# A change to a kernel

A Trainium2 kernel in raw Bass for eight cores. Each change is traced through the code before it is run; then its result is given, and at the end why.

## The inputs

From the reference program:

~~~python
D_MODEL = 1024
BATCH = 8
SEQ = 2048
DEPTH = 2
DEC_BATCH = 128
DEC_SEQ = 1
PAST_LEN = 16384
PAGE_SIZE = 128
N_EVEN = (DEPTH + 1) // 2
N_ODD = DEPTH // 2
D_POOL = D_MODEL // 4
POOL_WINDOWS = (2, 4, 8, 16)
N_POOL_GROUPS = len(POOL_WINDOWS)
POOL_GROUP_DIM = D_POOL // N_POOL_GROUPS
POOL_BUF = max(POOL_WINDOWS) - 1
D_HGRN = D_MODEL - D_POOL
HGRN_HEAD_DIM = 128
N_HGRN_HEADS = D_HGRN // HGRN_HEAD_DIM
HGRN_CHUNK = 32
D_EVEN_IN = D_POOL + 4 * D_HGRN
D_CONV = D_MODEL
CONV_WIDTH = 3
CONV_BUF = CONV_WIDTH - 1
D_FF = 4 * D_MODEL
EPS = 1e-6
kernel_name = "pool_hgrn2_shortconv_hybrid_step"
def setup_inputs(seed: int = 0) -> dict:
    key = jax.random.key(seed)
    ks = jax.random.split(key, 20)
    f32 = jnp.float32
    def nrm(k, shape, scale):
        return jax.random.normal(k, shape, f32) * scale
    return {
        "x_prompt": nrm(ks[0], (BATCH, SEQ, D_MODEL), 1.0),
        "x_sample": nrm(ks[1], (DEC_BATCH, DEC_SEQ, D_MODEL), 1.0),
        "state_pool": nrm(ks[2], (N_EVEN, DEC_BATCH, POOL_BUF, D_POOL), 1.0),
        "state_hgrn": nrm(ks[3], (N_EVEN, DEC_BATCH, N_HGRN_HEADS, HGRN_HEAD_DIM, HGRN_HEAD_DIM), 0.5),
        "state_conv": nrm(ks[4], (N_ODD, DEC_BATCH, CONV_BUF, D_CONV), 0.5),
        "norm_mix": 1.0 + nrm(ks[5], (DEPTH, D_MODEL), 0.02),
        "norm_mlp": 1.0 + nrm(ks[6], (DEPTH, D_MODEL), 0.02),
        "norm_final": 1.0 + nrm(ks[7], (D_MODEL,), 0.02),
        "even_w_in": nrm(ks[8], (N_EVEN, D_MODEL, D_EVEN_IN), D_MODEL ** -0.5),
        "pool_w": nrm(ks[9], (N_EVEN, N_POOL_GROUPS, POOL_GROUP_DIM, POOL_GROUP_DIM), POOL_GROUP_DIM ** -0.5),
        "pool_scale": 0.5 + nrm(ks[10], (N_EVEN, D_POOL), 0.05),
        "hgrn_lb_logits": nrm(ks[11], (DEPTH + 1, D_HGRN), 0.1),
        "hgrn_gain": 1.0 + nrm(ks[12], (N_EVEN, D_HGRN), 0.02),
        "even_w_out": nrm(ks[13], (N_EVEN, D_MODEL, D_MODEL), D_MODEL ** -0.5),
        "odd_w_in": nrm(ks[14], (N_ODD, D_MODEL, 3 * D_CONV), D_MODEL ** -0.5),
        "conv_w": nrm(ks[15], (N_ODD, CONV_WIDTH, D_CONV), CONV_WIDTH ** -0.5),
        "odd_w_out": nrm(ks[16], (N_ODD, D_CONV, D_MODEL), D_CONV ** -0.5),
        "ff_w1": nrm(ks[17], (DEPTH, D_MODEL, D_FF), D_MODEL ** -0.5),
        "ff_w2": nrm(ks[18], (DEPTH, D_FF, D_MODEL), D_FF ** -0.5),
    }
~~~

## The kernel

This version passes the check below. Parts that the changes do not touch are left out, as marked.

~~~python
import numpy as np
import ml_dtypes
from contextlib import ExitStack
from collections import deque
import concourse.bass as bass
import concourse.mybir as mybir
from concourse.bass_utils import run_bass_kernel_spmd
F32 = mybir.dt.float32
BF16 = mybir.dt.bfloat16
AF = mybir.ActivationFunctionType
ALU = mybir.AluOpType
AX = mybir.AxisListType
NT = 2048
NSMP = 16
NTOK = NT + NSMP
EPS = 1e-6
NSLOT = 6
NPAGE = 27
PGW = 528
SAME_ENGINE_SYNC = True
EMBED_WAITS = True
U_HEAD = 0
U_POOL = 6
# ... lines 24 to 28 left out
NU = 51
class Buf:
    __slots__ = ("name", "w", "r", "wt", "rt")
    def __init__(self, name):
        self.name = name
        self.w = None
        self.r = {}
        self.wt = 0.0
        self.rt = 0.0
class DSem:
    def __init__(self, h):
        self.h = h
        self.count = 0
class Prog:
    ENG = ("sp", "act", "dve", "pool", "pe")
    def __init__(self):
        self.streams = {e: [] for e in self.ENG}
        self.seq = {e: 0 for e in self.ENG}
        self.waited = {e: {} for e in self.ENG}
        self.esem = {}
        self.dsems = []
# ... lines 50 to 58 left out
    def _waits(self, eng, reads, writes, extra=()):
# ... lines 60 to 62 left out
        def add(tok):
            if tok is None:
                return
            if tok[0] == "e":
                if tok[1] == eng and (eng == "pe" or not SAME_ENGINE_SYNC):
                    return
                k = ("e", tok[1])
            else:
                k = ("d", id(tok[1]))
            if self.waited[eng].get(k, 0) >= tok[2]:
                return
            if k not in need or need[k][2] < tok[2]:
                need[k] = tok
# ... lines 76 to 84 left out
        for k, tok in need.items():
            self.waited[eng][k] = tok[2]
            sem = self.esem[tok[1]] if tok[0] == "e" else tok[1].h
            out.append((sem, tok[2]))
# ... lines 89 to 99 left out
    def op(self, eng, fn, reads=(), writes=(), multi=False):
        waits = self._waits(eng, reads, writes)
        self.seq[eng] += 1
        tok = ("e", eng, self.seq[eng])
        self.streams[eng].append((waits, fn, "multi" if multi else True))
        self._mark(tok, reads, writes)
        return tok
    def dma(self, q, dsem, fns, reads=(), writes=()):
        extra = []
        if dsem.count > 0:
            extra.append(("d", dsem, dsem.count))
        waits = self._waits(q, reads, writes, extra)
        dsem.count += 16 * len(fns)
        tok = ("d", dsem, dsem.count)
        def run(eng, fns=fns, h=dsem.h):
            for f in fns:
                f(eng).then_inc(h, 16)
            return None
        self.streams[q].append((waits, run, False))
        self._mark(tok, reads, writes)
        return tok
class Op:
    __slots__ = ("eng", "fn", "reads", "writes", "multi", "dsem", "occ", "dur", "lat", "tab", "nbytes")
    def __init__(self, eng, fn, reads, writes, multi=False, dsem=None, occ=0.1, dur=0.1, lat=0.12, tab=None, nbytes=0):
        self.eng = eng
        self.fn = fn
        self.reads = Prog._flat(reads)
        self.writes = Prog._flat(writes)
        self.multi = multi
        self.dsem = dsem
        self.occ = occ
        self.dur = dur
        self.lat = lat
        self.tab = tab
        self.nbytes = nbytes
class Thread:
    __slots__ = ("gen", "prio", "name", "pend", "block", "done")
    def __init__(self, gen, prio, name):
        self.gen = gen
        self.prio = prio
        self.name = name
        self.pend = None
        self.block = None
        self.done = False
class Pool:
    def __init__(self, items):
        self.items = deque(items)
    def put(self, *xs):
# ... lines 148 to 168 stand in the diff
        for i in range(start, start + k):
            assert self.used[i]
            self.used[i] = False
# ... lines 172 to 177 stand in the diff
        self.free = {e: 0.0 for e in Prog.ENG}
        self.tab = None
        self.dma_free = 0.0
        self.threads = []
        self.ev = set()
    def spawn(self, gen, prio, name=""):
        th = Thread(gen, prio, name)
        self.threads.append(th)
        self.step(th, None)
# ... lines 187 to 199 left out
    def unblock(self):
        moved = True
        while moved:
            moved = False
            self.threads = [t for t in self.threads if not t.done]
            for th in sorted(self.threads, key=lambda t: t.prio):
# ... lines 206 to 220 left out
                else:
                    got = b[1].grab(b[2])
# ... lines 223 to 236 left out
    def commit(self, op, t):
# ... lines 238 to 241 left out
        if op.dsem is None:
# ... lines 243 to 245 left out
        else:
# ... lines 247 to 250 left out
            self.prog.dma(op.eng, op.dsem, op.fn, op.reads, op.writes)
# ... lines 252 to 255 left out
    def run(self):
        while True:
            self.unblock()
            best = None
            for th in self.threads:
                if th.pend is None:
                    continue
                for op in th.pend:
# ... lines 264 to 270 stand in the diff
                        best = (key, th, op, t)
            if best is None:
                live = [t.name for t in self.threads if not t.done]
                assert not live, ("stuck", live)
                return
            _, th, op, t = best
            self.commit(op, t)
            self.step(th, None)
def build():
# ... lines 280 to 284 left out
    xp = din("xp", [128, 8, NT])
# ... lines 286 to 296 left out
    nhp = dout("nhp", [6, 128, 128])
# ... lines 298 to 301 left out
    P = Prog()
    S = Sched(P)
    EV = S.ev
    with ExitStack() as es:
        E = es.enter_context
        def sb(name, shape, dt=F32):
            return E(nc.sbuf_tensor(name, shape, dt))
        x_sb = sb("x_sb", [128, 8, 1040])
        hT = sb("hT", [128, 8, NTOK], BF16)
        mixT = sb("mixT", [128, 8, NTOK], BF16)
        ring = sb("ring", [128, NSLOT, 4096], BF16)
        arena = sb("arena", [128, NPAGE * PGW])
        cst = sb("cst_s", [128, KC_COLS])
        cstb = sb("cstb_s", [128, 256], BF16)
        wblk = sb("wblk", [128, 2, 128], BF16)
# ... lines 317 to 323 stand in the diff
        pst = [E(nc.psum_tensor(f"pp{i}", [128, 512], F32)) for i in range(8)]
        identf = cst[:, 0:128]
        maskT = cst[:, 128:256]
        gcols = cst[:, 256:288]
# ... lines 328 to 332 left out
        gaincol = cst[:, 380:386]
        gfin = cst[:, 388:396]
        onesf = cst[:, 396:524]
        identb = cstb[:, 0:128]
        onesb = cstb[:, 128:256]
        for e in Prog.ENG:
            P.esem[e] = E(nc.semaphore(f"es_{e}"))
        def new_dsem(name):
            d = DSem(E(nc.semaphore(name)))
            P.dsems.append(d)
            return d
        ring_ds = [new_dsem(f"ds_ring{i}") for i in range(NSLOT)]
        xy_ds = [new_dsem(f"ds_xy{i}") for i in range(8)]
# ... lines 346 to 349 left out
        def misc():
            d = misc_ds[misc_ptr[0] % len(misc_ds)]
            misc_ptr[0] += 1
            return d
# ... lines 354 to 361 left out
        def bx(c, a, b):
            return [Bx_[c][i] for i in segs(XB, a, b)]
        def bh(c, a, b):
            return [Bh_[c][i] for i in segs(TB, a, b)]
        def bhall(a, b):
            return [x for c in range(8) for x in bh(c, a, b)]
        def bm(c, a, b):
            return [Bm_[c][i] for i in segs(TB, a, b)]
        B_ring = [Buf(f"ring{i}") for i in range(NSLOT)]
# ... lines 371 to 382 stand in the diff
        def ncols(ap):
            n = 1
            for d in list(ap.shape)[1:]:
                n *= int(d)
            return n
# ... lines 388 to 390 left out
        def ACT(out, in_, func, R, W, scale=1.0, bias=0.0, accum=None):
            def f(e):
                if accum is None:
                    return e.activation(out=out, in_=in_, func=func, bias=bias, scale=scale)
                return e.activation(out=out, in_=in_, func=func, bias=bias, scale=scale, accum_out=accum)
            d = 0.19 + ncols(out) / 1200.0
            if not isinstance(scale, float):
                d += 0.093
            if not isinstance(bias, float):
                d += 0.093
            if accum is not None:
                d += 0.19
            return Op("act", f, R, W, multi=accum is not None, occ=d - 0.07, dur=d, tab=TABS.get(func))
        def dcost(n, rate, over=0.16):
            return over + n / 960.0 / rate
# ... lines 406 to 411 stand in the diff
                if op1 is None:
                    return e.tensor_scalar(out=out, in0=in0, scalar1=s1, scalar2=None, op0=op0)
                return e.tensor_scalar(out=out, in0=in0, scalar1=s1, scalar2=s2, op0=op0, op1=op1)
            d = dcost(ncols(out), 2, 0.22)
            return Op(eng, f, R, W, occ=d, dur=d)
        def STT(out, in0, scalar, in1, op0, op1, R, W):
            d = dcost(ncols(out), 1, 0.21)
            return Op("dve", lambda e: e.scalar_tensor_tensor(out=out, in0=in0, scalar=scalar, in1=in1,
                                                              op0=op0, op1=op1), R, W, occ=d, dur=d)
        def CP(out, in_, R, W, eng="dve"):
            d = dcost(ncols(out), 1)
            return Op(eng, lambda e: e.tensor_copy(out=out, in_=in_), R, W, occ=d, dur=d)
        def MEMSET(ap, val, W, eng="dve"):
            d = dcost(ncols(ap), 1, 0.06)
            return Op(eng, lambda e: e.memset(ap, val), (), W, occ=d, dur=d)
        def SCAN(out, d0, d1, initial, R, W):
            d = 0.2 + ncols(out) / 480.0
            return Op("dve", lambda e: e.tensor_tensor_scan(out=out, data0=d0, data1=d1, initial=initial,
                                                            op0=ALU.add, op1=ALU.add), R, W, occ=d, dur=d)
        def MMG(mms, R, W, passes=1):
            def f(e):
                ins = None
                for (o, l, r, s, t) in mms:
                    ins = e.matmul(o, l, r, start=s, stop=t)
                return ins
            d = passes * sum(max(ncols(o) / 2400.0 + 0.0035, 0.03) for (o, l, r, s, t) in mms) + 0.01
            return Op("pe", f, R, W, multi=True, occ=d, dur=d, lat=0.22)
        def TRG(trs, R, W):
            def f(e):
                ins = None
                for (o, i, idn) in trs:
                    ins = e.transpose(out=o, in_=i, identity=idn)
                return ins
            d = sum(max(ncols(o) / 2400.0 + 0.01, 0.03) for (o, i, idn) in trs) + 0.01
            return Op("pe", f, R, W, multi=True, occ=d, dur=d, lat=0.22)
        def DMA(q, dsem, pairs, R, W, nbytes, **kw):
            fns = [(lambda e, o=o, i=i: e.dma_start(out=o, in_=i, **kw)) for (o, i) in pairs]
            return Op(q, fns, R, W, dsem=dsem, occ=0.55 * len(pairs), nbytes=nbytes)
        def pgf(p, n=512):
            return arena[:, p * PGW:p * PGW + n]
        def pgh(p, hi):
            return arena[:, p * PGW + 256 * hi:p * PGW + 256 * hi + 256].bitcast(BF16)
        def pgb(p, n=1):
# ... lines 455 to 461 stand in the diff
            return ("wait", keys)
        def TAKE(pool, n=1):
            return ("take", pool, n)
        def GRAB(*sizes):
            return ("grab", PAGES, list(sizes))
        loaded = {}
        unit_cols = {u: 4096 for u in range(NU)}
# ... lines 469 to 485 stand in the diff
            s = loaded.pop(key)
            RING.put(s)
            quota.put(0)
        def g_const():
            yield DMA("act", misc(), [(cst[:, :], cst_d), (cstb[:, :], cstb_d)], (), [B_const], nbytes=300000)
# ... lines 491 to 497 left out
            yield DMA("pool", new_dsem("ds_wblk"), [
# ... lines 499 to 506 left out
            yield TT(t[:, 0:6], lbl[:, 0:6], lbl[:, 6:12], ALU.add, [B_const], [B_tmpc])
            yield TT(t[:, 0:6], t[:, 0:6], lbl[:, 12:18], ALU.add, [B_const, B_tmpc], [B_tmpc])
            yield Op("dve", lambda e: e.reciprocal(out=tmpc[:, 6:12], in_=tmpc[:, 0:6]), [B_tmpc], [B_tmpc], occ=0.2, dur=0.2)
            yield TT(hcols[:, 0:6], lbl[:, 0:6], t[:, 6:12], ALU.mult, [B_const, B_tmpc], [B_hcols])
            yield TS(hcols[:, 6:12], hcols[:, 0:6], -1.0, ALU.mult, [B_hcols], [B_hcols], s2=1.0, op1=ALU.add)
# ... lines 512 to 518 stand in the diff
            sq = [(pgf(pS, N), pgb(pS)), (pgf(pT, N), pgb(pT))]
            for c in range(8):
                yield WAIT(("x", n, a, c))
                if c == 0:
                    yield ACT(acc, xap(c), AF.Square, xbf(c), BA_)
# ... lines 524 to 530 stand in the diff
            yield ACT(lt, bank(pk)[:, 0:N], AF.Ln, [B_ps[pk]], Bl, scale=1.0 / 1024, bias=EPS)
            PS.put(pk)
            yield ACT(rs, lt, AF.Exp, Bl, Br, scale=-0.5)
            PAGES.put(pA)
            PAGES.put(pS)
# ... lines 536 to 540 left out
            else:
                for c in range(8):
# ... lines 543 to 547 left out
                    pairs = [(yp[:, c, a:e], pgf(py, e - a))]
# ... lines 549 to 555 left out
        def xloc(half, a, b):
            o = 1024 * half
            return (lambda c: x_sb[:, c, a - o:b - o]), (lambda c: bx(c, a - o, b - o))
        def g_x0():
# ... lines 560 to 572 stand in the diff
                    yield WAIT(("hT", 0, 1024))
                ap = mixT[:, :, 1024:2048].bitcast(F32)
                for q in range(4):
                    yield DMA("sp", stg_ds[q], [(ap[:, 2 * q:2 * q + 2, :], xp[:, 2 * q:2 * q + 2, a:a + 512])], (),
# ... lines 577 to 583 stand in the diff
            xv, BX = pgf(pX, 128), pgb(pX)
            sv, BS = pgf(pS, 128), pgb(pS)
            st = pgf(pS, 384)
# ... lines 587 to 605 left out
        def g_x1r():
            yield WAIT(("op_done", 0, 1))
            (p,) = yield GRAB(1)
            yield DMA("sp", misc(), [(pgf(p, 128), xs)], (), pgb(p), nbytes=65536)
            xst["s"] = p
            for c in range(8):
                (p,) = yield GRAB(2)
# ... lines 613 to 737 stand in the diff
            pg = yield GRAB(4, 1, 1, 1, 1, 1)
            Shf = arena[:, pg[0] * PGW:pg[0] * PGW + 2048]
            Sh = Shf.rearrange("p (b v) -> p b v", v=128)
            BSh = [Buf(f"sh{h}_{g}") for g in range(4)]
# ... lines 742 to 809 left out
            PS.put(ko)
            yield STT(mixT[:, 2 + h, NT:NTOK], t1_s, gaincol[:, h:h + 1], sgT, ALU.mult, ALU.mult,
                      Bs + [B_const], bm(2 + h, NT, NTOK))
            EV.add(("mix", 2 + h, 4))
# ... lines 814 to 835 stand in the diff
            Bu, BA, BB = (pgb(pgs[i]) for i in range(3))
            dbf, Bd = pgh(pgs[3], 0), pgb(pgs[3])
            fx, Bfx = pgf(pgs[4])[:, 0:16], pgb(pgs[4])
            if c == 1:
                C_, BC = pgf(pgs[5], 528), pgb(pgs[5])
            else:
                C_, BC = B_, BB
            for t in (2 * half, 2 * half + 1):
                tk = slice(t * 512, (t + 1) * 512)
                yield WAIT(("hT", 0, t * 512))
                (ku,) = yield TAKE(PS)
                yield MMG([(bank(ku), ring[:, sl, kc * 256 + c * 128:kc * 256 + (c + 1) * 128], hT[:, kc, tk], kc == 0, kc == 7)
                           for kc in range(8)], [B_ring[sl]] + bhall(t * 512, t * 512 + 512), [B_ps[ku]])
                yield CP(ue[:, 0:16], pcar[:, c, :], [B_pcar[c]], Bu)
# ... lines 850 to 865 stand in the diff
                if t == 0:
                    for (lo, hi, sel) in ((0, 64, lo_), (64, 128, hi_)):
                        yield TT(fx[lo:hi, :], sel[lo:hi, 16:32], cfixw[lo:hi, c * 16:(c + 1) * 16], ALU.mult,
                                 [B_const] + BA + BB + BC, Bfx)
# ... lines 870 to 880 left out
        def g_pool_sample(sl):
            yield WAIT(("hT", 0, NT))
            Rw = [B_ring[sl]] + bhall(NT, NTOK)
# ... lines 884 to 909 left out
            for c in range(2):
                yield ACT(mixT[:, c, NT:NTOK], bank(ku)[:, c * 16:(c + 1) * 16], AF.Copy, [B_ps[ku], B_const], bm(c, NT, NTOK),
                          scale=pscale[:, c:c + 1])
# ... lines 913 to 918 left out
        def g_pools(half):
            key = ("P", half)
            yield WAIT(("ld", key), "const")
            sl = loaded[key]
            S.spawn(g_pool(half, 0, sl), 7, "pool0")
            yield WAIT(("poolc", half, 0))
            yield from g_pool(half, 1, sl)
# ... lines 926 to 932 stand in the diff
            out = [t for t in range(4) if t * 512 < b and t * 512 + 512 > a]
            return out + ([4] if b > NT else [])
        def g_add(half, c, a, b, pk, ev, src=None):
# ... lines 936 to 948 left out
        def g_outproj(half, layer, n):
            kA, kB = ("W", half, layer, 0), ("W", half, layer, 1)
            yield WAIT(("ld", kA), ("ld", kB))
            sl = (loaded[kA], loaded[kB])
            for (a, b) in DT[half]:
                if layer == 0:
                    yield WAIT(*[("mix", c, t) for c in range(8) for t in htiles(a, b)])
# ... lines 956 to 1044 left out
        def g_conv_chain(half, c):
# ... lines 1046 to 1083 left out
            if half == 1:
                csam["n"] = csam.get("n", 0) + 1
                if csam["n"] == 8:
                    yield DMA("sp", misc(), [(ncs, pgf(csam["new"], 256)), (ncp, ccar[:, :, :])], pgb(csam["new"]) + B_ccar, (),
                              nbytes=131072)
                    PAGES.put(csam["st"])
                    PAGES.put(csam["new"])
        def g_conv(half):
# ... lines 1092 to 1095 left out
            for c in range(8):
                key = ("C", half, c)
                yield WAIT(("ld", key))
                sl = loaded[key]
                S.spawn(g_conv_chain(half, c), 2, f"cchain{c}")
                for (a, b) in DT[half]:
                    yield WAIT(("hT", 2, a))
                    got = []
# ... lines 1104 to 1123 left out
        def dense_seq(half):
# ... lines 1125 to 1129 left out
            out += [(("C", half, c), U_CONV + c) for c in range(8)]
            out += [(("W", half, 1, i), U_OO + i) for i in range(2)]
            for s in range(8):
                out.append((("F1", half, 1, s), U_FF1 + 2 * s))
# ... lines 1134 to 1154 stand in the diff
        S.spawn(g_denses(), 20, "dense")
        def g_pools1():
            yield WAIT(("op0", 0))
            yield from g_pools(1)
        S.spawn(g_pools1(), 15, "pools1")
        S.run()
        final_waits = [(d.h, d.count) for d in P.dsems if d.count > 0]
        def make_body(name, final=False):
            def body(eng):
                for waits, fn, inc in P.streams[name]:
                    embed = None
                    if EMBED_WAITS and inc is True and waits:
                        embed = waits[-1]
                        waits = waits[:-1]
                    for sem, val in waits:
                        eng.wait_ge(sem, val)
# ... lines 1171 to 1173 left out
                    if inc:
                        ins.then_inc(P.esem[name], 1)
                if final:
                    for h_, v_ in final_waits:
                        eng.wait_ge(h_, v_)
# ... lines 1179 to 1203 left out
    for half in range(2):
# ... lines 1205 to 1215 left out
def kernel(x_prompt, x_sample, state_pool, state_hgrn, state_conv, norm_mix, norm_mlp, norm_final,
# ... lines 1217 to 1259 left out
        sl = slice(16 * c, 16 * (c + 1))
# ... lines 1261 to 1267 left out
    R = res.results
    S = lambda a: np.ascontiguousarray(a, dtype=np.float32)
# ... lines 1270 to 1281 left out
~~~

## The check

Each version is built for the chip and then run in the instruction-level simulator with its race detector on. The run must end, and the outputs must be finite and agree with the reference within bounds. A version can fail by a data race, a semaphore race, a deadlock, NaN or inf, wrong values, a read of memory that it has not written, or a refusal by the build. The simulator fills memory that was never written with NaN and refuses most reads of bytes that still belong to an earlier tile.

## Change 1, to the kernel above

~~~diff
--- before.py
+++ after.py
@@ -148,21 +148,29 @@
         for x in xs:
             self.items.append(x)
 class Pages:
-    def __init__(self, n):
+    def __init__(self, n, bufs):
         self.used = [False] * n
+        self.bufs = bufs
+    def age(self, i):
+        return max(max(b.wt, b.rt) for b in self.bufs[i])
     def grab(self, sizes):
         mark = list(self.used)
-        got = []
-        for k in sizes:
-            order = range(len(mark) - k + 1) if k == 1 else range(len(mark) - k, -1, -1)
-            for s in order:
-                if not any(mark[s:s + k]):
-                    break
-            else:
+        got = [None] * len(sizes)
+        for idx in sorted(range(len(sizes)), key=lambda i: -sizes[i]):
+            k = sizes[idx]
+            best = None
+            for s in range(len(mark) - k + 1):
+                if any(mark[s:s + k]):
+                    continue
+                key = (max(self.age(i) for i in range(s, s + k)), s)
+                if best is None or key < best:
+                    best = key
+            if best is None:
                 return None
+            s = best[1]
             for i in range(s, s + k):
                 mark[i] = True
-            got.append(s)
+            got[idx] = s
         self.used = mark
         return got
     def put(self, start, k=1):
@@ -172,6 +180,7 @@
 class Sched:
     PRIO_W = 0.006
     TAB = 1.3
+    TABW = 0.6
     DMA_RATE = {"sp": 200e3, "act": 200e3, "pool": 270e3}
     def __init__(self, prog):
         self.prog = prog
@@ -264,7 +273,7 @@
                     t = self.ready(op)
                     key = t + th.prio * self.PRIO_W
                     if op.tab is not None and op.tab != self.tab:
-                        key += self.TAB
+                        key += self.TABW
                     if len(th.pend) > 1:
                         key += op.dur * 0.5
                     if best is None or key < best[0]:
@@ -317,7 +326,7 @@
         hcols = sb("hcols", [128, 32])
         tmpc = sb("tmpc", [128, 20])
         zcol = sb("zcol", [128, 1])
-        gsm = sb("gsm", [128, 6, 16])
+        gsm = sb("gsm", [128, 6, 24])
         Vc = sb("Vc", [128, 6, 128])
         pcar = sb("pcar", [128, 2, 16])
         ccar = sb("ccar", [128, 8, 2])
@@ -371,12 +380,13 @@
         B_pg = [[Buf(f"pg{i}lo"), Buf(f"pg{i}hi")] for i in range(NPAGE)]
         B_ps = [Buf(f"ps{i}") for i in range(8)]
         B_const = Buf("const")
+        B_poolser = Buf("poolser")
         B_wblk = Buf("wblk")
         B_hcols = Buf("hcols")
         B_tmpc = Buf("tmpc")
         B_gM = [Buf(f"gM{i}") for i in range(6)]
-        B_gE = [Buf(f"gE{i}") for i in range(6)]
-        B_gC = [Buf(f"gC{i}") for i in range(6)]
+        B_gE = [[Buf(f"gE{i}_{k}") for k in range(2)] for i in range(6)]
+        B_gC = [[Buf(f"gC{i}_{k}") for k in range(2)] for i in range(6)]
         B_V = [Buf(f"V{i}") for i in range(6)]
         B_pcar = [Buf("pcar0"), Buf("pcar1")]
         B_ccar = [Buf(f"ccar{i}") for i in range(8)]
@@ -406,6 +416,9 @@
         def TT(out, in0, in1, op, R, W, eng="dve"):
             fast = out.dtype == BF16 and in0.dtype == BF16 and in1.dtype == BF16 and not (isps(in0) or isps(in1))
             d = dcost(ncols(out), 2 if fast else 1)
+            if eng == "pool":
+                d = 0.25 + ncols(out) / 480.0
+                W = list(W) + [B_poolser]
             return Op(eng, lambda e: e.tensor_tensor(out=out, in0=in0, in1=in1, op=op), R, W, occ=d, dur=d)
         def TS(out, in0, s1, op0, R, W, s2=None, op1=None, eng="dve"):
             def f(e):
@@ -455,7 +468,7 @@
             return [B_pg[i] for i in range(p, p + n)]
         PS = Pool(range(8))
         RING = Pool(range(NSLOT))
-        PAGES = Pages(NPAGE)
+        PAGES = Pages(NPAGE, B_pg)
         bank = lambda k: pst[k][:, :]
         bank_bf = lambda k: pst[k][:, :].bitcast(BF16)
         def WAIT(*keys):
@@ -469,17 +482,22 @@
         unit_cols[U_POOL] = 2048
         for c in range(8):
             unit_cols[U_CONV + c] = 3072
-        Q_HEAD = Pool(range(4))
+        Q_HEAD = Pool(range(NSLOT))
+        Q_HEAD1 = Pool(range(2))
         Q_DENSE = Pool(range(4))
-        def g_load(seq, quota):
+        def g_load(seq, quota, gates={}):
             for key, u in seq:
+                after_ = ()
+                if key in gates:
+                    yield WAIT(gates[key][0])
+                    after_ = gates[key][1]
                 yield TAKE(quota)
                 (s,) = yield TAKE(RING)
                 pairs = []
                 for c0 in range(0, unit_cols[u], 2048):
                     c1 = min(c0 + 2048, unit_cols[u])
                     pairs.append((ring[:, s, c0:c1], wst[u, :, c0:c1]))
-                yield DMA("pool", ring_ds[s], pairs, (), [B_ring[s]], nbytes=unit_cols[u] * 512)
+                yield DMA("pool", ring_ds[s], pairs, after_, [B_ring[s]], nbytes=unit_cols[u] * 512)
                 loaded[key] = s
                 EV.add(("ld", key))
         def release(key, quota):
@@ -512,7 +530,7 @@
             yield TS(hcols[:, 12:18], hcols[:, 6:12], -1.0, ALU.mult, [B_hcols], [B_hcols])
             EV.add("const")
         OML, NOML = 6, 12
-        def g_norm(n, a, b, xap, xbf, final=False):
+        def g_norm(n, a, b, xap, xbf, final=False, seng="dve"):
             N = b - a
             pA, pS, pT = yield GRAB(1, 1, 1)
             acc, BA_ = pgf(pA, N), pgb(pA)
@@ -524,7 +542,7 @@
                 else:
                     s_, Bs_ = sq[c % 2]
                     yield ACT(s_, xap(c), AF.Square, xbf(c), Bs_)
-                    yield TT(acc, acc, s_, ALU.add, BA_ + Bs_, BA_)
+                    yield TT(acc, acc, s_, ALU.add, BA_ + Bs_, BA_, eng=seng)
             (pk,) = yield TAKE(PS)
             yield MMG([(bank(pk)[:, 0:N], onesf, acc, True, True)], BA_ + [B_const], [B_ps[pk]], passes=4)
             (lt, Bl), (rs, Br) = sq
@@ -560,13 +578,17 @@
             for t in range(2):
                 a = t * 512
                 for q in range(4):
-                    yield DMA("sp", xy_ds[4 * t + q], [(x_sb[:, 2 * q:2 * q + 2, a:a + 512], xp[:, 2 * q:2 * q + 2, a:a + 512])], (),
+                    extra = [B_ring[loaded[("H", 0, 0)]]] if t == 1 and q == 0 else []
+                    yield DMA("sp", xy_ds[4 * t + q], [(x_sb[:, 2 * q:2 * q + 2, a:a + 512], xp[:, 2 * q:2 * q + 2, a:a + 512])], extra,
                               bx(2 * q, a, a + 512) + bx(2 * q + 1, a, a + 512), nbytes=524288)
                     EV.add(("x", 0, a, 2 * q))
                     EV.add(("x", 0, a, 2 * q + 1))
+                    EV.add(("xl", t, q))
                 S.spawn(g_norm(0, a, a + 512, *xloc(0, a, a + 512)), 5, f"norm0_{t}")
+                if t == 0:
+                    yield WAIT(("ld", ("H", 0, 0)))
         def g_x1():
-            yield WAIT(("hT", 0, 512))
+            yield WAIT(("ld", ("H", 0, 5)))
             for t in (2, 3):
                 a = t * 512
                 if t == 3:
@@ -577,7 +599,7 @@
                               bm(2 * q, 1024, 2048) + bm(2 * q + 1, 1024, 2048), nbytes=524288)
                     EV.add(("x", 0, a, 2 * q))
                     EV.add(("x", 0, a, 2 * q + 1))
-                S.spawn(g_norm(0, a, a + 512, lambda c, ap=ap: ap[:, c, :], lambda c: bm(c, 1024, 2048)), 60, f"norm0_{t}")
+                S.spawn(g_norm(0, a, a + 512, lambda c, ap=ap: ap[:, c, :], lambda c: bm(c, 1024, 2048), seng="pool"), 60, f"norm0_{t}")
             S.spawn(g_norm0_s(), 61, "norm0_s")
         def g_norm0_s():
             pX, pS = yield GRAB(1, 1)
@@ -613,125 +635,157 @@
                 yield DMA("sp", xy_ds[c], [(pgf(p, 1024), xp[:, c, 1024:2048])], (), pgb(p, 2), nbytes=524288)
                 xst[c] = p
                 EV.add(("xr", c))
-        def g_head(h, half):
-            yield WAIT(("ld", ("H", half, h)), "const")
+        gst = {}
+        def g_front(h, t):
+            half = t // 2
+            T0 = t * 512
+            yield WAIT(("ld", ("H", half, h)), "const", ("hT", 0, T0))
             sl = loaded[("H", half, h)]
-            pg = yield GRAB(1, 1, 1, 1, 1, 1, 1, 1)
-            Bp = [pgb(p) for p in pg]
-            s1, sgi, lf, G0, En = (pgf(pg[i]) for i in range(5))
-            Bs1, Bsgi, Blf, BG, BEn = Bp[0:5]
-            Gx = pgf(pg[3], 514)
-            G = Gx[:, 1:513]
-            Ee, BEe = sgi, Bsgi
-            rel = lf
-            vtok, qd = pgh(pg[5], 0), pgh(pg[5], 1)
-            kd, kt = pgh(pg[6], 0), pgh(pg[6], 1)
-            sm, sg = pgh(pg[7], 0), pgh(pg[7], 1)
-            Bv, Bq = [Bp[5][0][0]], [Bp[5][0][1]]
-            Bkd, Bkt = [Bp[6][0][0]], [Bp[6][0][1]]
-            Bsm, Bsg = [Bp[7][0][0]], [Bp[7][0][1]]
-            Spb, BSp = pgh(pg[2], 0), [Bp[2][0][0]]
-            osq, Bosq = pgh(pg[2], 1), [Bp[2][0][1]]
-            V3 = arena[:, pg[3] * PGW + 4:pg[3] * PGW + 388].rearrange("p (j v) -> p j v", v=128)
-            rstd, Brstd = s1, Bs1
-            t1, Bt1 = En, BEn
-            M, ce, cc = gsm[:, h, 0:5], gsm[:, h, 5:9], gsm[:, h, 9:13]
-            BM, Bce, Bcc = [B_gM[h]], [B_gE[h]], [B_gC[h]]
-            BSpj = [[Buf(f"spb{h}_{half}_{j}")] for j in range(4)]
-            BVj = [[Buf(f"v{h}_{half}_{j}")] for j in range(3)]
-            yield MEMSET(Gx[:, 0:1], 0.0, BG)
+            p1, p2, p3 = yield GRAB(1, 1, 1)
+            s1, Bs1 = pgf(p1), pgb(p1)
+            vtok, sg = pgh(p2, 0), pgh(p2, 1)
+            Bv, Bsg = [B_pg[p2][0]], [B_pg[p2][1]]
+            sgi, Bsgi = pgf(p3), pgb(p3)
+            tk = slice(T0, T0 + 512)
+            Rw = [B_ring[sl]] + bhall(T0, T0 + 512)
             def Wt(kc, a, b):
                 return ring[:, sl, kc * 512 + a:kc * 512 + b]
-            for t in (2 * half, 2 * half + 1):
-                T0 = t * 512
-                tk = slice(T0, T0 + 512)
-                yield WAIT(("hT", 0, t * 512))
-                Rw = [B_ring[sl]] + bhall(T0, T0 + 512)
-                (kf,) = yield TAKE(PS)
-                yield MMG([(bank(kf), Wt(kc, 128, 256), hT[:, kc, tk], kc == 0, kc == 7) for kc in range(8)], Rw, [B_ps[kf]])
-                (ki,) = yield TAKE(PS)
-                yield MMG([(bank(ki)[:, j * 128:(j + 1) * 128], hT[:, kc, T0 + j * 128:T0 + (j + 1) * 128], Wt(kc, 256, 384),
-                            kc == 0, kc == 7) for j in range(4) for kc in range(8)], Rw, [B_ps[ki]])
-                yield ACT(s1, bank(kf), AF.Sigmoid, [B_ps[kf]], Bs1, scale=-1.0)
-                PS.put(kf)
-                (kg,) = yield TAKE(PS)
-                yield MMG([(bank(kg), Wt(kc, 384, 512), hT[:, kc, tk], kc == 0, kc == 7) for kc in range(8)], Rw, [B_ps[kg]])
-                yield ACT(sgi, bank(ki), AF.Sigmoid, [B_ps[ki]], Bsgi)
-                yield TT(vtok, bank(ki), sgi, ALU.mult, [B_ps[ki]] + Bsgi, Bv)
-                PS.put(ki)
-                (kq,) = yield TAKE(PS)
-                yield MMG([(bank(kq), Wt(kc, 0, 128), hT[:, kc, tk], kc == 0, kc == 7) for kc in range(8)], Rw, [B_ps[kq]])
-                yield ACT(sg, bank(kg), AF.Sigmoid, [B_ps[kg]], Bsg)
-                PS.put(kg)
-                yield ACT(lf, s1, AF.Ln, Bs1 + [B_hcols], Blf + BSp + Bosq, scale=hcols[:, NOML + h:NOML + h + 1], bias=1.0)
-                yield SCAN(G, lf, zcol[:, 0:1].broadcast_to([128, 512]), 0.0, Blf + [B_hcols], BG + BVj)
-                G3 = G.rearrange("p (j t) -> p j t", t=128)
-                yield TT(rel.rearrange("p (j t) -> p j t", t=128), G3, G3[:, :, 63:64].broadcast_to([128, 4, 128]), ALU.subtract,
-                         BG, Blf)
-                yield CP(M[:, 1:5], Gx[:, 64:512:128], BG, BM)
-                yield ACT(Ee, rel, AF.Exp, Blf, BEe)
-                yield TT(ce, M[:, 1:5], M[:, 0:4], ALU.subtract, BM, Bce)
-                yield ACT(En, rel, AF.Exp, Blf, BEn, scale=-1.0)
-                yield TT(M[:, 0:1], M[:, 4:5], Gx[:, 512:513], ALU.subtract, BG + BM + Bce, BM)
-                yield TT(qd, bank(kq), Ee, ALU.mult, [B_ps[kq]] + BEe, Bq)
-                PS.put(kq)
-                yield ACT(cc, ce, AF.Exp, Bce, Bcc)
-                yield STT(kd, s1, hcols[:, OML + h:OML + h + 1], En, ALU.mult, ALU.mult, Bs1 + BEn + [B_hcols], Bkd)
-                (kp,) = yield TAKE(PS)
-                yield TRG([(bank_bf(kp)[:, j * 128:(j + 1) * 128], kd[:, j * 128:(j + 1) * 128], identb) for j in range(4)],
-                          Bkd + [B_const], [B_ps[kp]])
-                (ks,) = yield TAKE(PS)
-                yield MMG([(bank(ks)[:, j * 128:(j + 1) * 128], kd[:, j * 128:(j + 1) * 128], qd[:, j * 128:(j + 1) * 128], True, True)
-                           for j in range(4)], Bq + Bkd, [B_ps[ks]])
-                yield ACT(kt, bank_bf(kp)[:, 0:512], AF.Copy, [B_ps[kp]], Bkt)
-                PS.put(kp)
-                yield TT(sm.rearrange("p (j t) -> p j t", t=128), bank(ks).rearrange("p (j t) -> p j t", t=128),
-                         maskT.unsqueeze(1).broadcast_to([128, 4, 128]), ALU.mult, [B_ps[ks], B_const], Bsm)
-                PS.put(ks)
-                (kd_,) = yield TAKE(PS)
-                yield MMG([(bank(kd_)[:, j * 128:(j + 1) * 128], kt[:, j * 128:(j + 1) * 128], vtok[:, j * 128:(j + 1) * 128], True, True)
-                           for j in range(4)], Bv + Bkt, [B_ps[kd_]])
-                (ko,) = yield TAKE(PS)
-                Vin, BVin = Vc[:, h, :], [B_V[h]]
-                for j in range(4):
-                    Vout, BVout = (V3[:, j, :], BVj[j]) if j < 3 else (Vc[:, h, :], [B_V[h]])
-                    yield ACT(Spb[:, j * 128:(j + 1) * 128], Vin, AF.Copy, BVin + Bcc + Blf[0][1:], BSpj[j], scale=cc[:, j:j + 1])
-                    yield STT(Vout, Vin, cc[:, j:j + 1], bank(kd_)[:, j * 128:(j + 1) * 128], ALU.mult, ALU.add,
-                              BVin + Bcc + [B_ps[kd_]] + BG, BVout)
-                    yield MMG([(bank(ko)[:, j * 128:(j + 1) * 128], Spb[:, j * 128:(j + 1) * 128], qd[:, j * 128:(j + 1) * 128], True, False),
-                               (bank(ko)[:, j * 128:(j + 1) * 128], vtok[:, j * 128:(j + 1) * 128], sm[:, j * 128:(j + 1) * 128], False, True)],
-                              BSpj[j] + Bv + Bq + Bsm, [B_ps[ko]])
-                    Vin, BVin = Vout, BVout
-                PS.put(kd_)
-                if t == 2 * half + 1:
-                    release(("H", half, h), Q_HEAD) if half == 0 else None
-                yield ACT(osq, bank(ko), AF.Square, [B_ps[ko]], Bosq)
-                (km,) = yield TAKE(PS)
-                yield MMG([(bank(km), onesb, osq, True, True)], Bosq + [B_const], [B_ps[km]])
-                yield ACT(rstd, bank(km), AF.Ln, [B_ps[km]], Brstd, bias=EPS)
-                PS.put(km)
-                yield ACT(rstd, rstd, AF.Exp, Brstd, Brstd, scale=-0.5)
-                yield TT(t1, bank(ko), rstd, ALU.mult, [B_ps[ko]] + Brstd, Bt1)
-                PS.put(ko)
-                yield STT(mixT[:, 2 + h, tk], t1, gaincol[:, h:h + 1], sg, ALU.mult, ALU.mult,
-                          Bt1 + Bsg + [B_const], bm(2 + h, T0, T0 + 512))
-                EV.add(("mix", 2 + h, t))
-            if half == 1:
+            (kf,) = yield TAKE(PS)
+            yield MMG([(bank(kf), Wt(kc, 128, 256), hT[:, kc, tk], kc == 0, kc == 7) for kc in range(8)], Rw, [B_ps[kf]])
+            (ki,) = yield TAKE(PS)
+            yield MMG([(bank(ki)[:, j * 128:(j + 1) * 128], hT[:, kc, T0 + j * 128:T0 + (j + 1) * 128], Wt(kc, 256, 384),
+                        kc == 0, kc == 7) for j in range(4) for kc in range(8)], Rw, [B_ps[ki]])
+            yield ACT(s1, bank(kf), AF.Sigmoid, [B_ps[kf]], Bs1, scale=-1.0)
+            PS.put(kf)
+            (kg,) = yield TAKE(PS)
+            yield MMG([(bank(kg), Wt(kc, 384, 512), hT[:, kc, tk], kc == 0, kc == 7) for kc in range(8)], Rw, [B_ps[kg]])
+            yield ACT(sgi, bank(ki), AF.Sigmoid, [B_ps[ki]], Bsgi)
+            yield TT(vtok, bank(ki), sgi, ALU.mult, [B_ps[ki]] + Bsgi, Bv)
+            PS.put(ki)
+            PAGES.put(p3)
+            yield ACT(sg, bank(kg), AF.Sigmoid, [B_ps[kg]], Bsg)
+            PS.put(kg)
+            gst[(h, t)] = (p1, p2)
+            EV.add(("front", h, t))
+        def g_back(h, t):
+            half = t // 2
+            T0 = t * 512
+            tk = slice(T0, T0 + 512)
+            yield WAIT(("front", h, t))
+            (qt,) = yield TAKE(Q_BACK)
+            sl = loaded[("H", half, h)]
+            p1, p2 = gst.pop((h, t))
+            s1, Bs1 = pgf(p1), pgb(p1)
+            vtok, sg = pgh(p2, 0), pgh(p2, 1)
+            Bv, Bsg = [B_pg[p2][0]], [B_pg[p2][1]]
+            pg = yield GRAB(1, 1, 1, 1, 1, 1)
+            Bp = [pgb(p) for p in pg]
+            lf, Blf = pgf(pg[0]), Bp[0]
+            rel = lf
+            Spb, BSp = pgh(pg[0], 0), [Bp[0][0][0]]
+            osq, Bosq = pgh(pg[0], 1), [Bp[0][0][1]]
+            Gx, BG = pgf(pg[1], 514), Bp[1]
+            G = Gx[:, 1:513]
+            V3 = arena[:, pg[1] * PGW + 4:pg[1] * PGW + 388].rearrange("p (j v) -> p j v", v=128)
+            Ee, BEe = pgf(pg[2]), Bp[2]
+            En, BEn = pgf(pg[3]), Bp[3]
+            qd, kd = pgh(pg[4], 0), pgh(pg[4], 1)
+            kt, sm = pgh(pg[5], 0), pgh(pg[5], 1)
+            Bq, Bkd = [Bp[4][0][0]], [Bp[4][0][1]]
+            Bkt, Bsm = [Bp[5][0][0]], [Bp[5][0][1]]
+            rstd, Brstd = Ee, BEe
+            t1, Bt1 = En, BEn
+            par = t % 2
+            M = gsm[:, h, 0:5]
+            ce, cc = gsm[:, h, 5 + 8 * par:9 + 8 * par], gsm[:, h, 9 + 8 * par:13 + 8 * par]
+            BM, Bce, Bcc = [B_gM[h]], [B_gE[h][par]], [B_gC[h][par]]
+            BSpj = [[Buf(f"spb{h}_{t}_{j}")] for j in range(4)]
+            BVj = [[Buf(f"v{h}_{t}_{j}")] for j in range(3)]
+            yield ACT(lf, s1, AF.Ln, Bs1 + [B_hcols], Blf + BSp + Bosq, scale=hcols[:, NOML + h:NOML + h + 1], bias=1.0)
+            yield MEMSET(Gx[:, 0:1], 0.0, BG)
+            yield SCAN(G, lf, zcol[:, 0:1].broadcast_to([128, 512]), 0.0, Blf + [B_hcols], BG + BVj)
+            (kq,) = yield TAKE(PS)
+            yield MMG([(bank(kq), ring[:, sl, kc * 512:kc * 512 + 128], hT[:, kc, tk], kc == 0, kc == 7) for kc in range(8)],
+                      [B_ring[sl]] + bhall(T0, T0 + 512), [B_ps[kq]])
+            if par == 1 and half == 0:
+                release(("H", half, h), Q_HEAD)
+            G3 = G.rearrange("p (j t) -> p j t", t=128)
+            yield TT(rel.rearrange("p (j t) -> p j t", t=128), G3, G3[:, :, 63:64].broadcast_to([128, 4, 128]), ALU.subtract,
+                     BG, Blf)
+            if par == 1:
+                yield WAIT(("M", h, t - 1))
+            elif half == 1:
+                yield WAIT(("M", h, 1))
+            yield ACT(Ee, rel, AF.Exp, Blf, BEe)
+            yield CP(M[:, 1:5], Gx[:, 64:512:128], BG, BM)
+            yield TT(ce, M[:, 1:5], M[:, 0:4], ALU.subtract, BM, Bce)
+            yield ACT(En, rel, AF.Exp, Blf, BEn, scale=-1.0)
+            yield TT(M[:, 0:1], M[:, 4:5], Gx[:, 512:513], ALU.subtract, BG + BM + Bce, BM)
+            EV.add(("M", h, t))
+            yield TT(qd, bank(kq), Ee, ALU.mult, [B_ps[kq]] + BEe, Bq)
+            PS.put(kq)
+            yield STT(kd, s1, hcols[:, OML + h:OML + h + 1], En, ALU.mult, ALU.mult, Bs1 + BEn + [B_hcols], Bkd)
+            PAGES.put(p1)
+            yield ACT(cc, ce, AF.Exp, Bce, Bcc)
+            (kp,) = yield TAKE(PS)
+            yield TRG([(bank_bf(kp)[:, j * 128:(j + 1) * 128], kd[:, j * 128:(j + 1) * 128], identb) for j in range(4)],
+                      Bkd + [B_const], [B_ps[kp]])
+            (ks,) = yield TAKE(PS)
+            yield MMG([(bank(ks)[:, j * 128:(j + 1) * 128], kd[:, j * 128:(j + 1) * 128], qd[:, j * 128:(j + 1) * 128], True, True)
+                       for j in range(4)], Bq + Bkd, [B_ps[ks]])
+            yield ACT(kt, bank_bf(kp)[:, 0:512], AF.Copy, [B_ps[kp]], Bkt)
+            PS.put(kp)
+            yield TT(sm.rearrange("p (j t) -> p j t", t=128), bank(ks).rearrange("p (j t) -> p j t", t=128),
+                     maskT.unsqueeze(1).broadcast_to([128, 4, 128]), ALU.mult, [B_ps[ks], B_const], Bsm)
+            PS.put(ks)
+            (kd_,) = yield TAKE(PS)
+            yield MMG([(bank(kd_)[:, j * 128:(j + 1) * 128], kt[:, j * 128:(j + 1) * 128], vtok[:, j * 128:(j + 1) * 128], True, True)
+                       for j in range(4)], Bv + Bkt, [B_ps[kd_]])
+            if par == 1:
+                yield WAIT(("V", h, t - 1))
+            elif half == 1:
+                yield WAIT(("V", h, 1))
+            (ko,) = yield TAKE(PS)
+            Vin, BVin = Vc[:, h, :], [B_V[h]]
+            for j in range(4):
+                Vout, BVout = (V3[:, j, :], BVj[j]) if j < 3 else (Vc[:, h, :], [B_V[h]])
+                yield ACT(Spb[:, j * 128:(j + 1) * 128], Vin, AF.Copy, BVin + Bcc + Blf[0][1:], BSpj[j], scale=cc[:, j:j + 1])
+                yield STT(Vout, Vin, cc[:, j:j + 1], bank(kd_)[:, j * 128:(j + 1) * 128], ALU.mult, ALU.add,
+                          BVin + Bcc + [B_ps[kd_]] + BG, BVout)
+                yield MMG([(bank(ko)[:, j * 128:(j + 1) * 128], Spb[:, j * 128:(j + 1) * 128], qd[:, j * 128:(j + 1) * 128], True, False),
+                           (bank(ko)[:, j * 128:(j + 1) * 128], vtok[:, j * 128:(j + 1) * 128], sm[:, j * 128:(j + 1) * 128], False, True)],
+                          BSpj[j] + Bv + Bq + Bsm, [B_ps[ko]])
+                Vin, BVin = Vout, BVout
+            PS.put(kd_)
+            PAGES.put(pg[1])
+            PAGES.put(pg[4])
+            PAGES.put(pg[5])
+            EV.add(("V", h, t))
+            yield ACT(osq, bank(ko), AF.Square, [B_ps[ko]], Bosq)
+            (km,) = yield TAKE(PS)
+            yield MMG([(bank(km), onesb, osq, True, True)], Bosq + [B_const], [B_ps[km]])
+            yield ACT(rstd, bank(km), AF.Ln, [B_ps[km]], Brstd, bias=EPS)
+            PS.put(km)
+            yield ACT(rstd, rstd, AF.Exp, Brstd, Brstd, scale=-0.5)
+            yield TT(t1, bank(ko), rstd, ALU.mult, [B_ps[ko]] + Brstd, Bt1)
+            PS.put(ko)
+            yield STT(mixT[:, 2 + h, tk], t1, gaincol[:, h:h + 1], sg, ALU.mult, ALU.mult,
+                      Bt1 + Bsg + [B_const], bm(2 + h, T0, T0 + 512))
+            EV.add(("mix", 2 + h, t))
+            PAGES.put(p2)
+            if t == 3:
                 yield ACT(cc[:, 0:1], M[:, 0:1], AF.Exp, BM, Bcc, scale=-1.0)
-                so = s1[:, 0:128]
-                yield ACT(so, Vc[:, h, :], AF.Copy, [B_V[h]] + Bcc, Bs1, scale=cc[:, 0:1])
-                yield DMA("sp", misc(), [(nhp[h], so)], Bs1, (), nbytes=65536)
-                for p in pg:
-                    PAGES.put(p)
+                so = t1[:, 0:128]
+                yield ACT(so, Vc[:, h, :], AF.Copy, [B_V[h]] + Bcc, Bt1, scale=cc[:, 0:1])
+                yield DMA("sp", misc(), [(nhp[h], so)], Bt1, (), nbytes=65536)
+            for i in (0, 2, 3):
+                PAGES.put(pg[i])
+            Q_BACK.put(qt)
+            if par == 1:
+                EV.add(("head", h, half))
+            if t == 3:
                 yield from g_head_sample(h, sl)
-                release(("H", half, h), Q_HEAD)
-            else:
-                for p in pg:
-                    PAGES.put(p)
-            active[0] -= 1
-            ndone[0] += 1
-            if ndone[0] == 12:
-                Q_DENSE.put(0, 0)
+                release(("H", half, h), Q_HEAD1)
         def g_head_sample(h, sl):
             yield WAIT(("hT", 0, NT))
             Rw = [B_ring[sl]] + bhall(NT, NTOK)
@@ -814,22 +868,24 @@
             PAGES.put(pg[0], 4)
             for p in pg[1:]:
                 PAGES.put(p)
-        active = [0]
-        ndone = [0]
-        def head_limit(half):
-            if half == 0:
-                return 3 if ("poolp", 0) in EV else 2
-            if ("op0", 0) not in EV:
-                return 2
-            return 1
-        def g_heads():
-            i = 0
+        Q_BACK = Pool(range(3))
+        Q_FRONT = Pool(range(4))
+        def g_fronts():
             for half in range(2):
                 for h in range(6):
-                    yield ("cond", lambda half=half: active[0] < head_limit(half))
-                    active[0] += 1
-                    S.spawn(g_head(h, half), 8 + 2 * i if half == 0 else 14, f"head{half}{h}")
-                    i += 1
+                    for t in (2 * half, 2 * half + 1):
+                        (q,) = yield TAKE(Q_FRONT)
+                        if half == 1:
+                            yield WAIT(("head", 5, 0))
+                        yield from g_front(h, t)
+                        S.spawn(g_backq(h, t, q), 4 + 2 * h if half == 0 else 14, f"back{h}_{t}")
+        def g_backq(h, t, q):
+            yield from g_back(h, t)
+            Q_FRONT.put(q)
+            ndone[0] += 1
+            if ndone[0] == 24:
+                Q_DENSE.put(0, 0)
+        ndone = [0]
         def g_pool(half, c, sl):
             pgs = yield GRAB(1, 1, 1, 1, 1, 1) if c == 1 else GRAB(1, 1, 1, 1, 1)
             ue, A_, B_ = (pgf(pgs[i], 528) for i in range(3))
@@ -850,16 +906,16 @@
                 yield ACT(ue[:, 16:528], bank(ku), AF.Copy, [B_ps[ku]], Bu)
                 PS.put(ku)
                 yield CP(pcar[:, c, :], ue[:, 512:528], Bu, [B_pcar[c]])
-                yield TT(A_[:, 2:528], ue[:, 2:528], ue[:, 1:527], ALU.add, Bu, BA)
+                yield TT(A_[:, 2:528], ue[:, 2:528], ue[:, 1:527], ALU.add, Bu, BA, eng="pool")
                 if c == 0:
-                    yield TT(B_[64:128, 4:528], A_[64:128, 4:528], A_[64:128, 2:526], ALU.add, BA, BB)
+                    yield TT(B_[64:128, 4:528], A_[64:128, 4:528], A_[64:128, 2:526], ALU.add, BA, BB, eng="pool")
                     yield STT(dbf[0:64, :], A_[0:64, 16:528], 0.5, ue[0:64, 16:528], ALU.mult, ALU.subtract, BA + Bu, Bd)
                     yield STT(dbf[64:128, :], B_[64:128, 16:528], 0.25, ue[64:128, 16:528], ALU.mult, ALU.subtract, BB + Bu, Bd)
                     lo_, hi_ = A_, B_
                 else:
-                    yield TT(B_[:, 4:528], A_[:, 4:528], A_[:, 2:526], ALU.add, BA, BB)
-                    yield TT(C_[:, 8:528], B_[:, 8:528], B_[:, 4:524], ALU.add, BB, BC)
-                    yield TT(A_[64:128, 16:528], C_[64:128, 16:528], C_[64:128, 8:520], ALU.add, BC + BA, BA)
+                    yield TT(B_[:, 4:528], A_[:, 4:528], A_[:, 2:526], ALU.add, BA, BB, eng="pool")
+                    yield TT(C_[:, 8:528], B_[:, 8:528], B_[:, 4:524], ALU.add, BB, BC, eng="pool")
+                    yield TT(A_[64:128, 16:528], C_[64:128, 16:528], C_[64:128, 8:520], ALU.add, BC + BA, BA, eng="pool")
                     yield STT(dbf[0:64, :], C_[0:64, 16:528], 0.125, ue[0:64, 16:528], ALU.mult, ALU.subtract, BC + Bu, Bd)
                     yield STT(dbf[64:128, :], A_[64:128, 16:528], 0.0625, ue[64:128, 16:528], ALU.mult, ALU.subtract, BA + Bu, Bd)
                     lo_, hi_ = C_, A_
@@ -926,7 +982,7 @@
             EV.add(("poolp", half))
             if half == 1:
                 yield from g_pool_sample(sl)
-            release(key, Q_HEAD)
+            release(key, Q_HEAD if half == 0 else Q_HEAD1)
         DT = [[(0, 512), (512, 1024)], [(1024, 1376), (1376, 1728), (1728, 2064)]]
         NPAIR = 4
         def htiles(a, b):
@@ -1134,21 +1190,22 @@
                 if s % 2:
                     out += [(("F2", half, 1, s - 1 + i), U_FF1 + 2 * (s - 1 + i) + 1) for i in range(2)]
             return out
-        def head_seq():
-            out = []
-            for half in range(2):
-                hs = [(("H", half, h), U_HEAD + h) for h in range(6)]
-                hs.insert(2, (("P", half), U_POOL))
-                out += hs
-            return out
+        def head_seq(half):
+            hs = [(("H", half, h), U_HEAD + h) for h in range(6)]
+            hs.insert(3 if half == 0 else 1, (("P", half), U_POOL))
+            return hs
         def g_dense_load():
             yield WAIT(("ld", ("H", 0, 5)))
             yield from g_load(dense_seq(0) + dense_seq(1), Q_DENSE)
-        S.spawn(g_load(head_seq(), Q_HEAD), 40, "hload")
+        S.spawn(g_load(head_seq(0), Q_HEAD, {("H", 0, 0): (("xl", 0, 2), bx(4, 0, 512)), ("H", 0, 1): (("xl", 1, 1), bx(0, 512, 1024))}), 40, "hload")
+        def g_hload1():
+            yield WAIT(("ld", ("F1", 0, 0, 0)))
+            yield from g_load(head_seq(1), Q_HEAD1)
+        S.spawn(g_hload1(), 43, "hload1")
         S.spawn(g_x0(), 41, "x0")
         S.spawn(g_const(), 0, "const")
         S.spawn(g_dense_load(), 42, "dload")
-        S.spawn(g_heads(), 0, "heads")
+        S.spawn(g_fronts(), 6, "fronts")
         S.spawn(g_pools(0), 7, "pools0")
         S.spawn(g_x1(), 50, "x1")
         S.spawn(g_x1r(), 30, "x1r")
~~~

### Trace

1. Hunks in order.
- `Pages.grab`: picks free pages by oldest `wt`/`rt`, larger sizes first.
- `TABW`: scheduling key only.
- `gsm` grows to `[128, 6, 24]`; `B_gE`, `B_gC` split by parity; new `B_poolser`.
- `TT`: pool ops add `B_poolser` to their writes.
- Quotas `Q_HEAD` (6), `Q_HEAD1` (2); `g_load` gains gates.
- `g_norm` takes `seng`; `g_x0`, `g_x1` get new events and waits.
- `g_head` splits into `g_front` (3 pages, banks kf, ki, kg) and `g_back` (6 pages, six bank takes), with events M, V, front, head.
- `Q_BACK` (3), `Q_FRONT` (4), `g_fronts`, `g_backq`.
- `g_pool`: five adds move to pool.
- Load order and spawns: `hload`, `hload1`.

2. Pool operands. `acc`, `s_`, `A_`, `B_`, `C_`, `ue` are fp32 arena views in SBUF, none in PSUM. Both inputs of each add start on the same partition. Successive pool ops all write `B_poolser`, and `add` skips same-engine tokens only for "pe", so each waits on the one before. The DVE readers list `BA`, `BB`, `BC` and wait on the pool token.

3. `gsm` indices. par 0: `ce` 5:9, `cc` 9:13. par 1: `ce` 13:17, `cc` 17:21. All fit in 24. `ce` is written by `TT(ce, ...)` under `Bce` and `cc` by `ACT(cc, ce, ...)` under `Bcc` before their reads. Back (h,1) reads `M[:, 0:1]` after `WAIT(("M", h, 0))`; back (h,2) after `("M", h, 1)`; back (h,3) after `("M", h, 2)`. `B_gM[h]` supplies the semaphore. The V events follow the same chain over `B_V[h]`. The first write of `M[:, 0:1]` and `Vc` is in left-out lines.

4. Ring release. `release(("H", 0, h))` comes after the kq matmul of back (h,1). Has back (h,0) read `loaded` and issued its kq by then? Both share a priority, back (h,0) is spawned a whole front earlier, and its ops become ready first. The order is likely but not forced; a break would be a `KeyError` at build. A reload writes `B_ring[s]` and so waits for the committed PE readers.

5. Gates. `extra = [B_ring[loaded[("H", 0, 0)]]]` is evaluated after `WAIT(("ld", ("H", 0, 0)))`. That load needs `("xl", 0, 2)`, set in t = 0 before the wait. `("xl", 1, 1)` follows at t = 1. No cycle forms.

6. Sub-buffers inside a page. `Spb` lies in the low half of `pg[0]`, yet its writes are recorded under fresh names: `ACT(Spb..., BVin + Bcc + Blf[0][1:], BSpj[j])`. `V3` lies in `pg[1]` and is written under `BVj[j]`. Do later owners of those pages see the last accesses? The next owner waits only on `B_pg[p]`.

7. Page `pg[1]`. It is put back right after the j loop. Run the loop:
- j=0: ACT reads `Vc`; STT writes V3[0], reading `BG`.
- j=1, 2: ACT reads V3[j-1] under `BVj[j-1]`; STT writes V3[j].
- j=3: ACT reads V3[2] with reads `BVj[2] + Bcc + Blf[0][1:]`, no `BG`. The STT then reads V3[2] and `BG`, and writes `Vc` under `B_V[h]`.

The page's last reader token is the j=3 STT on DVE. Does that STT come after the j=3 ACT? Its writes are `B_V[h]`, whose last ACT reader is j=0. Its reads are `BVj[2]`, `Bcc`, `B_ps[kd_]` and `BG`; read after read adds no wait, and the writer of `Bcc` is the earlier Exp. So the STT does not wait for the j=3 ACT. A next owner that waits on the STT token has no order with the ACT read of V3[2], columns 4+256 = 260 to 388 of the page.

8. What closed this in the passing code. The page stayed with the thread. The next SCAN wrote `BG + BVj` with the same `BVj` objects, so it waited on the ACT read. At the end of a half the pages went back only after `osq`, `rstd`, `t1` and the final STT, a chain that starts from the j=3 matmul, which waits on the j=3 ACT. The change makes `BVj` fresh per (h, t) and moves `PAGES.put(pg[1])` ahead of that chain. Both closures are gone.

9. Can a new owner write without the chain? Uses of a regrabbed page include:
- `G` of another back: `MEMSET(Gx[:, 0:1])` then SCAN over columns 1:513. The SCAN waits on the new back's `ACT(lf, ...)`. That covers the j=3 read only if it was committed later on ACT, which holds when its GRAB came after the put.
- `s1`, `sgi`, `lf`, `Ee`: ACT writers wait on the DVE token, not on their own engine's j=3 op, unless an earlier same-engine wait already passed it.
- `g_x1r`: `DMA("sp", xy_ds[c], [(pgf(p, 1024), ...)], (), pgb(p, 2))` waits only on the page tokens and its own semaphore.
- `g_pool`: `CP(ue[:, 0:16])` misses the columns of V3[2], and the ACT copy follows.

A back blocked in `GRAB(1, 1, 1, 1, 1, 1)` is the likely taker. Demand is 3×6 for backs, up to 4×2 plus 1 for fronts, and 5 to 6 for pool, against 27 pages, so freed pages are taken at once. Its first op, `ACT(lf, ...)`, writes 512 columns of its `pg[0]`. The freed `pg[4]` and `pg[5]` carry the later PE token, so by age the old `pg[1]` sorts ahead of them. That ACT waits on `Bs1` (an older ACT token) and on the page's DVE token. Neither covers the j=3 ACT read, which may be the preceding ACT instruction. The Trainium skill does not say whether a ScalarE write may pass an earlier ScalarE read; with no semaphore between them only queue order stands. A DMA or DVE taker lacks even that. With 24 backs, this opening occurs 24 times.

10. Page `pg[0]`. Is the first `Spb` write ordered after the reads of `rel`? The Exp ops reading `rel` are ACT ops, and `ACT(cc, ce)` follows; `Spb` waits on `Bcc`, a later ACT token. The SCAN read precedes through DVE `ce`. At release, the token on the page's high half is the `km` matmul reading `osq`; the Trainium skill (TensorE: Matmul & The Clock Gate) states that matmuls end in program order, so earlier reads of `Spb` are covered for a next owner that waits on that half.

11. Pages `pg[4]`, `pg[5]`, `p1`, `p2`, `p3`. Each last reader lists the page name (`Bq`, `Bsm`, `Bkt`, `Bs1`, `Bsg`, `Bsgi`). The `nhp` DMA reads `Bt1`, so the next writer of `pg[3]` waits on it.

12. Build stall. A front grabs 3 pages at once and a back 6; backs can hold kq or kd_ while waiting on M or V from an earlier back that took `Q_BACK` first. Half 1 shares 27 pages with 17 from `g_x1r` once `op_done` fires, and `Q_HEAD1` holds H(1,0) and P(1) until `op0`. The dense code that frees these is left out, so "stuck" is possible but not shown.

13. Weighing. The printed lines show a lost order: the ACT reads of V3 at j=1, 2 and 3 against the next writer of the early-released `pg[1]`. Whether it is exposed depends on which thread takes the page, but it recurs for every back under page pressure. A build stall or `KeyError` would come first but is not established. The forecast is a data race on the arena page.

Verdict before the run: it fails with a data race (chance of passing: 27 in 100).

### Result

The version passed the check. It also gave the right result on a Trainium2 chip.

## Why change 1 passed

A near version failed with a data race:

~~~text
RaceCondition: Serialization hazard (Pool instruction with Q7 core 0 reading SBUF partitions 64-79 then Pool instruction with Q7 core 4 reading SBUF partitions 64-79): the earlier instruction is Pool instruction #29 and engine Pool is only synchronized with Pool instructions through #28 when the current instruction issues; two Q7 cores both reading, or both writing, the same 16 SBUF partitions at the same time can corrupt data and hang the Pool engine (seen on trn2 hardware). Make the Pool engine wait for the earlier instruction's completion before it issues the current one.
Earlier instruction:
[cut]
~~~

From that version to this one:

~~~diff
--- before.py
+++ after.py
@@ -381,4 +381,5 @@
         B_ps = [Buf(f"ps{i}") for i in range(8)]
         B_const = Buf("const")
+        B_poolser = Buf("poolser")
         B_wblk = Buf("wblk")
         B_hcols = Buf("hcols")
@@ -418,4 +419,5 @@
             if eng == "pool":
                 d = 0.25 + ncols(out) / 480.0
+                W = list(W) + [B_poolser]
             return Op(eng, lambda e: e.tensor_tensor(out=out, in0=in0, in1=in1, op=op), R, W, occ=d, dur=d)
         def TS(out, in0, s1, op0, R, W, s2=None, op1=None, eng="dve"):
~~~

The adds moved to the Pool engine are where the near version broke. Five window adds in `g_pool` and the `acc` adds of `g_norm` (`seng="pool"`) now share that queue; before the change they ran on DVE.

The deciding rule comes from the message: two Q7 cores must not both read, or both write, the same 16 partitions at once, so Pool must wait for its earlier instruction. In the near version, #29 read partitions 64-79 with core 0, a later instruction read them with core 4, and Pool was synchronized only through #28. The message, as printed here, does not name the pair. It is likely an add sliced `[64:128, ...]` followed by a 128-partition add that shared no `Buf` with it.

`W = list(W) + [B_poolser]` makes every pool `TT` write one common name. `add` drops a same-engine token only for "pe" while `SAME_ENGINE_SYNC = True`, so each add waits on `es_pool` for the previous add.

On trn2 this has been seen to corrupt data and hang the engine, as the message says; the near version was not run on a chip.

The simulator pass and the chip result cover this schedule only.

The trace in hindsight. Step 9 drew too much from "by age the old `pg[1]` sorts ahead of them", which orders only the three pages put together, and took it to make that page the new `pg[0]`. `GRAB(1, 1, 1, 1, 1, 1)` needs six free pages and the put supplies three. A back that this put unblocks therefore already had at least three, freed earlier and likely older, and `grab` gives `pg[0]` the oldest. Writes to the later pages past column 0 follow the new `ACT(lf, ...)`, committed after the j=3 read.

Step 9 also left `s1`, `sgi` and the `ue` copy open. Each waits on a matmul committed after the j=3 `MMG`, which reads `BSpj[j]`, and matmuls end in order. "24 times" counts releases, not exposures.

Step 7's missing name is real and stands in the passing version. A `g_x1r` DMA or `g_norm` Square taking that page is not closed by a printed line; no run shows it. Step 2 found `B_poolser` without the core-overlap reason. Step 4's "a break would be a `KeyError` at build" covers only a late read of `loaded`: if back (h,0) already held `sl` and issued its kq after the release, it could read the weights of the next unit loaded into that slot. Step 12 says that `Q_HEAD1` holds H(1,0) until `op0`, but no printed line makes H(1,0) wait for `op0`; it is released after back (0,3) and its sample step, and only P(1) waits for that event.

To carry over. When adds move to the Pool engine and some start at partition 64, check that each pool op waits on the previous one even where they share no data. When a page is freed with one reader unrecorded, work out which slot the allocator gives it next and follow that writer's waits through other engines before forecasting a race.
